# A change to a kernel

A Trainium2 kernel in raw Bass. Each change is traced through the code before it is run; then its result is given, and at the end why.

## The inputs

From the reference program:

~~~python
D_MODEL = 1024
BATCH = 1
SEQ = 512
DEPTH = 2
DEC_BATCH = 8
DEC_SEQ = 1
PAST_LEN = 1024
PAGE_SIZE = 128
F32 = jnp.float32
HEAD_DIM = 64
POOL_WINDOWS = (2, 4, 8, 16)
POOL_GROUPS = len(POOL_WINDOWS)
POOL_DIM = D_MODEL // 4
POOL_GROUP = POOL_DIM // POOL_GROUPS
POOL_BUF = max(POOL_WINDOWS) - 1
NSA_DIM = D_MODEL - POOL_DIM
NSA_HEADS = NSA_DIM // HEAD_DIM
NSA_KV_HEADS = 4
NSA_REP = NSA_HEADS // NSA_KV_HEADS
KV_DIM = NSA_KV_HEADS * HEAD_DIM
CMP_LEN = 32
CMP_STRIDE = 16
SLC_LEN = 64
SLC_TOP = 16
WINDOW = 512
QBLOCK = 128
IN_DIM_EVEN = POOL_DIM + NSA_DIM + 6 * KV_DIM + 3 * NSA_HEADS
RWKV_HEAD = 64
RWKV_HEADS = D_MODEL // RWKV_HEAD
DECAY_LORA = 64
AAA_LORA = 64
MV_LORA = 32
GATE_LORA = 128
LN_X_EPS = 64e-5
D_FF = 4 * D_MODEL
PLE_DIM = 256
RMS_EPS = 1e-6
N_EVEN = (DEPTH + 1) // 2
N_ODD = DEPTH // 2
NEG_INF = -1e30
SEL_BIG = 1e9
kernel_name = 'pool_nsa_rwkv7_hybrid_step'
~~~

The reference program's inputs, by name, type and shape:

~~~text
x_prompt: float32 [1, 512, 1024]
x_sample: float32 [8, 1, 1024]
cache_k: float32 [1, 80, 128, 2, 4, 64]
cache_v: float32 [1, 80, 128, 2, 4, 64]
page_table: int32 [8, 8]
state_win_k: float32 [1, 8, 512, 4, 64]
state_win_v: float32 [1, 8, 512, 4, 64]
state_pool: float32 [1, 8, 15, 256]
state_shift: float32 [1, 8, 1024]
state_wkv: float32 [1, 8, 16, 64, 64]
p_prompt: float32 [2, 1, 512, 256]
p_sample: float32 [2, 8, 1, 256]
norm_mix: float32 [2, 1024]
norm_mlp: float32 [2, 1024]
norm_ple: float32 [2, 1024]
mlp_w1: float32 [2, 1024, 4096]
mlp_w2: float32 [2, 4096, 1024]
ple_proj: float32 [2, 256, 1024]
ple_gate: float32 [2, 1024, 1024]
even_w_in: float32 [1, 1024, 2596]
even_w_out: float32 [1, 1024, 1024]
pool_w: float32 [1, 4, 64, 64]
pool_scale: float32 [1, 256]
q_gain: float32 [1, 64]
k_gain: float32 [1, 3, 64]
cmp_pe: float32 [1, 2, 32, 64]
cmp_w: float32 [1, 2, 32, 64, 64]
rwkv_mu: float32 [1, 6, 1024]
rwkv_wr: float32 [1, 1024, 1024]
rwkv_wk: float32 [1, 1024, 1024]
rwkv_wv: float32 [1, 1024, 1024]
rwkv_wo: float32 [1, 1024, 1024]
rwkv_w0: float32 [1, 1024]
rwkv_w1: float32 [1, 1024, 64]
rwkv_w2: float32 [1, 64, 1024]
rwkv_a0: float32 [1, 1024]
rwkv_a1: float32 [1, 1024, 64]
rwkv_a2: float32 [1, 64, 1024]
rwkv_v0: float32 [0, 1024]
rwkv_v1: float32 [0, 1024, 32]
rwkv_v2: float32 [0, 32, 1024]
rwkv_g1: float32 [1, 1024, 128]
rwkv_g2: float32 [1, 128, 1024]
rwkv_kk: float32 [1, 1024]
rwkv_ka: float32 [1, 1024]
rwkv_rk: float32 [1, 16, 64]
rwkv_lnw: float32 [1, 1024]
rwkv_lnb: float32 [1, 1024]
~~~

## The kernel

This version passes the check below. Parts that the changes do not touch are left out, as marked.

~~~python
import math
from contextlib import ExitStack
import numpy as np
import concourse.bass as bass
from concourse import mybir
F32 = mybir.dt.float32
F32R = mybir.dt.float32r
I32 = mybir.dt.int32
ALU = mybir.AluOpType
ACT = mybir.ActivationFunctionType
AX = mybir.AxisListType
D, SEQ, NS, PAST, PAGE = 1024, 512, 8, 1024, 128
T = SEQ + NS
HT = T // 2
KC = D // 128
HD, HEADS, GROUPS, REP = 64, 12, 4, 3
NQ = SEQ // 128
PAGES = PAST // PAGE
WIN = 512
CL, CS = 32, 16
NC_P = SEQ // CS - 1
NC_S = PAST // CS - 1
UW = 2048
RING = 4
HROWS = 20
# ... lines 26 to 29 left out
EPS = 1e-6
# ... lines 31 to 33 left out
V_PS, V_QG, V_KG = 152, 154, 155
NV = 158
C_SLC, C_NSLC, C_WIN, C_NWIN, C_CMP = 0, 1024, 1032, 1544, 1552
NCOL = C_CMP + NC_S
# ... lines 38 to 48 left out
def constants():
# ... lines 50 to 52 left out
    to_rows = (2 * np.arange(10)[None, :, None] + np.arange(128)[:, None, None] // 64
               == np.arange(HROWS)[None, None, :]).astype(np.float32)
    c["to_rows"] = to_rows
    c["from_rows"] = to_rows.transpose(2, 1, 0).copy()
    c["headones"] = np.kron(np.eye(2), np.ones((64, 64))).astype(np.float32)
# ... lines 58 to 82 left out
    b[:, C_CMP:] = -sl * (PAST - (CS * np.arange(NC_S) + CL - 1))[None, :]
# ... lines 84 to 103 left out
def build(nc, a, o):
    with ExitStack() as top:
        sb = lambda ctx, name, shape, dt=F32: ctx.enter_context(nc.sbuf_tensor(name, shape, dt))
        sem = lambda name: top.enter_context(nc.semaphore(name))
        P = top.enter_context(nc.psum_tensor("P", [128, 8, 512], F32))
        h = sb(top, "h", [128, KC, T])
        vec = sb(top, "vec", [128, NV])
# ... lines 111 to 113 left out
        headones = sb(top, "headones", [128, 128])
# ... lines 115 to 135 left out
        class Chain:
            def __init__(self, eng, s, key):
                self.eng, self.sem, self.key = eng, s, key
                state.setdefault(key, 0)
            def __call__(self, ins):
                state[self.key] += 1
                ins.then_inc(self.sem, 1)
                self.eng.wait_ge(self.sem, state[self.key])
# ... lines 144 to 231 left out
        def norm_dve(dve, step, i, dst, col, halves_of=None, n=0):
            dve.wait_ge(ssum_ready, i + 1)
            step(dve.tensor_scalar(halves(rstd[:, :]), P[:, 6:8, 0:HT], 1.0 / D, EPS, ALU.mult, ALU.add))
            dve.reciprocal(rstd[:, :], rstd[:, :]).then_inc(rvar_ready, 1)
            dve.wait_ge(rstd_ready, i + 1)
            for k in range(KC):
                dve.scalar_tensor_tensor(out=dst[:, k, :], in0=h[:, k, :], scalar=vec[:, col + k:col + k + 1],
# ... lines 239 to 244 left out
        def tail(layer, u0):
            HC = FF // 128 // 2
            with ExitStack() as ctx:
# ... lines 248 to 327 left out
                def _(dve):
                    step = Chain(dve, dve_step, "dve")
                    norm_dve(dve, step, n1, full, V_MLP + KC * layer, u, x_1)
                    for b, (up, t_up, down, t_down) in enumerate(halves_):
# ... lines 332 to 341 left out
                        for m in range(KC):
                            dve.wait_ge(tile_done, t_down + m + 1)
                            hv = halves(h[:, m, :])
                            dve.tensor_tensor(hv, hv, tile(t_down + m), ALU.add).then_inc(tile_free, 1)
# ... lines 346 to 349 left out
                    for m in range(KC):
# ... lines 351 to 354 left out
                        step(dve.tensor_tensor(h[:, m, :], h[:, m, :], full[:, m, :], ALU.add))
        def layer0():
            with ExitStack() as c0:
# ... lines 358 to 363 left out
                KCb = sb(c0, "KCb", [128, NS + 1, 2, NC_S])
# ... lines 365 to 374 left out
        def add_product(x, units, name):
            with ExitStack() as ctx:
# ... lines 377 to 380 left out
                with nc.Block(no_gpsimd_drain=True) as block:
# ... lines 382 to 398 left out
                    def _(dve):
                        for k in range(KC):
                            split_rest(dve, x0 + k, x[:, k, :], xs[0][:, k, :], xs[1][:, k, :])
                        for m in range(KC):
                            dve.wait_ge(tile_done, first + m + 1)
                            hv = halves(h[:, m, :])
                            dve.tensor_tensor(hv, hv, tile(first + m), ALU.add).then_inc(tile_free, 1)
        def project_in(xn, Z, gates):
            with ExitStack() as ctx:
# ... lines 408 to 411 left out
                zr = sb(ctx, "zr", [HROWS, T])
                to_rows = sb(ctx, "to_rows", [128, 10, HROWS])
                from_rows = sb(ctx, "from_rows", [HROWS, 10, 128])
# ... lines 415 to 432 left out
                with nc.Block(no_gpsimd_drain=True) as block:
# ... lines 434 to 437 left out
                    def _(sp):
                        for dst, src in ((wgl, "wgl"), (to_rows, "to_rows"), (from_rows, "from_rows")):
# ... lines 440 to 442 left out
                    def _(pe):
# ... lines 444 to 453 left out
                        for j in range(len(normed)):
                            pe.wait_ge(zsq_ready, j + 1)
                            for hf in range(2):
                                mm = pe.matmul(P[0:HROWS, 4 + hf, 0:HT], to_rows[:, j, :],
# ... lines 458 to 463 left out
                        for j in range(len(normed)):
                            if j >= 2:
                                pe.wait_ge(zb_read, j - 1)
                            for hf in range(2):
                                mm = pe.matmul(P[:, (6, 2)[j % 2] + hf, 0:HT], from_rows[:, j, :],
# ... lines 469 to 491 left out
                    def _(dve):
                        step = Chain(dve, dve_step, "dve")
                        norm_dve(dve, step, i, xn, V_MIX, xs, x0)
                        step(dve.tensor_scalar(qg[:, :], vec[:, V_QG:V_QG + 1], HD ** -0.5, None, ALU.mult))
                        dve.wait_ge(zss_ready, 1)
                        step(dve.tensor_scalar(halves(zr[:, :]), P[0:HROWS, 4:6, 0:HT], 1.0 / HD, EPS,
                                               ALU.mult, ALU.add))
                        dve.reciprocal(zr[:, :], zr[:, :]).then_inc(zvar_ready, 1)
                        for j, c in enumerate(normed):
                            dve.wait_ge(zb_done, j + 1)
                            col = V_KG + 1 + (j - 6) // 2
                            dve.scalar_tensor_tensor(out=halves(Z[:, c, :]), in0=halves(Z[:, c, :]),
                                                     scalar=qg[:, :] if j < 6 else vec[:, col:col + 1],
                                                     in1=P[:, (6, 2)[j % 2]:(6, 2)[j % 2] + 2, 0:HT],
                                                     op0=ALU.mult, op1=ALU.mult).then_inc(zb_read, 1)
        def pool_and_values(mix, Z, Vt, Vn):
            with ExitStack() as ctx:
# ... lines 509 to 526 left out
                with nc.Block(no_gpsimd_drain=True) as block:
# ... lines 528 to 570 left out
                    def _(dve):
# ... lines 572 to 578 left out
                        src = ext
                        for gi, w in enumerate(W):
                            dst = (wa, wb)[gi % 2]
                            step(dve.tensor_tensor(dst[:, :, w - 1:n], src[:, :, w - 1:n],
                                                   src[:, :, w // 2 - 1:n - w // 2], ALU.add))
                            c, r = gi // 2, slice(gi % 2 * 64, gi % 2 * 64 + 64)
                            step(dve.tensor_tensor(dev[r, c, 0:SEQ], dst[r, c, 15:n], inv[r, c, :], ALU.mult))
                            step(dve.tensor_reduce(psum_[r, c, :], past[r, c, :, 16 - w:15], AX.X, ALU.add))
                            src = dst
                        step(dve.tensor_tensor(dev[:, :, 0:SEQ], dev[:, :, 0:SEQ], Z[:, 0:2, 0:SEQ], ALU.subtract))
                        step(dve.tensor_tensor(psum_[:, :, :], psum_[:, :, :], Z[:, 0:2, SEQ:T], ALU.add))
                        for gi, w in enumerate(W):
                            c, r = gi // 2, slice(gi % 2 * 64, gi % 2 * 64 + 64)
                            mm = dve.scalar_tensor_tensor(out=dev[r, c, SEQ:T], in0=psum_[r, c, :], scalar=1.0 / w,
                                                          in1=Z[r, c, SEQ:T], op0=ALU.mult, op1=ALU.subtract)
                            step(mm)
                        dve.sem_inc(dev_ready, 1)
                        for c in range(2):
                            dve.wait_ge(pooled, c + 1)
                            b = (5, 0)[c]
                            step(dve.tensor_scalar(halves(mix[:, c, :]), P[:, b:b + 2, 0:HT],
                                                   vec[:, V_PS + c:V_PS + c + 1], None, ALU.mult))
        def compress_and_score(mix, Z, KCb, VCt, VCp, KB, pages):
            with ExitStack() as ctx:
                cw = sb(ctx, "cw", [128, 2, CL, 128])
                pe_ = sb(ctx, "pe_", [128, 2, CL])
                peb = sb(ctx, "peb", [128, 2])
                raw = [sb(ctx, "raw", [128, 3, 2, PAST]),
                       ring[:, 1:RING, :].rearrange("p r (g c) -> p r g c", g=2)]
                QA = sb(ctx, "QA", [128, 2, 64])
                spare = mix[:, 2:KC, :].rearrange("p k t -> p (k t)")
                kwin = [[spare[:, 0:WIN], spare[:, WIN:2 * WIN]], [spare[:, 2 * WIN:3 * WIN], rstd[:, 0:WIN]]]
                VCb = spare[:, 3 * WIN:3 * WIN + (NS + 1) * 2 * NC_S].rearrange("p (s g c) -> p s g c", s=NS + 1, g=2)
                QZ = Z[:, 0:2, :].rearrange("p k t -> p (k t)")[:, 0:1024].rearrange("p (g s c) -> p g s c", g=2, s=NS)
                rows_in = [sem(f"rows_in{i}") for i in range(2)]
                pages_in = sem("pages_in")
                cmp_done = sem("cmp_done")
                cmp_free = sem("cmp_free")
                scored = sem("scored")
                q_ready = sem("q_ready")
                peb_done = sem("peb_done")
                ksq_ready = sem("ksq_ready")
# ... lines 621 to 626 stand in the diff
                state["stage"] += 32
                landed = state["stage"]
                stored = state["stores"]
                state["stores"] += 32 * NS
# ... lines 631 to 638 stand in the diff
                        sp.dma_start(pages[:, :], a["page_table"]).then_inc(pages_in, 16)
                        sp.wait_ge(pages_in, 16)
                        for s in range(NS + 1):
                            if s < NS:
                                page = [sp.value_load(pages[0:1, s * PAGES + n:s * PAGES + n + 1], min_val=0,
                                                      max_val=a["rows"].shape[0] - 1) for n in range(PAGES)]
                                if s >= 2:
                                    sp.wait_ge(cmp_done, 2 * (s - 1))
                                    sp.wait_ge(stores, stored + 32 * (s - 1))
                                for n in range(PAGES):
                                    sp.dma_start(raw[s % 2][:, :, :, n * PAGE:(n + 1) * PAGE]
                                                 .rearrange("p k g c -> p (k g) c"), a["rows"][bass.ds(page[n], 1)]
                                                 .rearrange("o p k c -> p (o k) c")).then_inc(rows_in[s % 2], 16)
                                for g in range(2):
                                    sp.dma_start(kwin[s % 2][g], a["win_k"][s][:, g, :]).then_inc(rows_in[s % 2], 16)
                                if s == 0:
                                    sp.dma_start(pe_[:, :, :], a["cmp_pe"]).then_inc(stage_in, 16)
                                    sp.dma_start(cw[:, :, :, :], a["cmp_w"]).then_inc(stage_in, 16)
                            if s >= 1:
                                v = s - 1
# ... lines 659 to 664 stand in the diff
                        pe.wait_ge(q_ready, 1)
                        for s in range(NS + 1):
                            if s < NS:
                                pe.wait_ge(rows_in[s % 2], 16 * (PAGES + 2) * (s // 2 + 1))
                                for gp in range(2):
                                    kslc = raw[s % 2][:, 2, gp, :]
                                    for bank, keys in ((0, kslc[:, 0:512]), (1, kslc[:, 512:1024]),
                                                       (2, kwin[s % 2][gp])):
                                        mm = pe.matmul(P[64 * gp:64 * gp + 64, bank, :], QZ[:, gp, s, :], keys,
                                                       start=s == 0, stop=s == NS - 1)
                                mm.then_inc(scored, 1)
                                if s == 0:
                                    pe.wait_ge(stage_in, landed)
                                    for kv in range(2):
                                        for l in range(CL):
                                            mm = pe.matmul(P[:, 3, kv:kv + 1], cw[:, kv, l, :], pe_[:, kv, l:l + 1],
                                                           start=l == 0, stop=l == CL - 1)
                                    mm.then_inc(peb_done, 1)
                            for kv in range(2):
                                if s >= 2:
                                    pe.wait_ge(cmp_free, 2 * (s - 2) + kv + 1)
                                nc_, width = (NC_S, 2 * NC_S) if s < NS else (NC_P, 2 * NC_P)
                                for l in range(CL):
                                    rows = slice(l, l + CS * (nc_ - 1) + 1, CS)
                                    src = raw[s % 2][:, kv, :, rows] if s < NS else Z[:, KB(kv, 0):KB(kv, 0) + 2, rows]
                                    mm = pe.matmul(P[:, 4 + 2 * kv + s % 2, 0:width]
                                                   .rearrange("p (g c) -> p g c", g=2), cw[:, kv, l, :], src,
                                                   start=l == 0, stop=l == CL - 1)
# ... lines 693 to 702 stand in the diff
                            for s in range(NS):
                                pe.matmul(rows[:, 0:NC_S], QZ[:, gp, s, :], KCb[:, s, gp, :],
                                          start=s == 0, stop=s == NS - 1)
                            pe.matmul(rows[:, 64:72], QA[:, gp, :], Z[:, KB(2, gp), SEQ:T], start=True, stop=True)
                            pe.matmul(rows[:, 72:80], QA[:, gp, :], Z[:, KB(4, gp), SEQ:T], start=True, stop=True)
                        for s in range(NS):
                            for gp in range(2):
                                c = (2 * s + gp) * 128
                                mm = pe.transpose(P[0:NC_S, 4 + c // 512, c % 512:c % 512 + 128],
                                                  VCb[:, s, gp, :], ident[:, :])
                        mm.then_inc(vturned, 1)
                        pe.wait_ge(vct_copied, 2)
                        for j in range(4):
                            for gp in range(2):
                                mm = pe.matmul(P[32 * j:32 * j + 32, 4, gp * 128:(gp + 1) * 128],
                                               VCb[:, NS, gp, 0:32], ident[:, :], start=True, stop=True)
                        mm.then_inc(vturned, 1)
                    @block.scalar
                    def _(act):
                        act.wait_ge(cmp_free, 2 * NS + 2)
                        act.activation(sq, kflat, ACT.Square).then_inc(ksq_ready, 1)
                        act.wait_ge(kvar_ready, 1)
                        act.activation(kr, kr, ACT.Sqrt).then_inc(kroot_ready, 1)
                        act.wait_ge(vturned, 1)
                        for half in range(2):
                            act.activation(VCt[0:NC_S, 4 * half:4 * half + 4, :],
                                           P[0:NC_S, 4 + 2 * half:6 + 2 * half, :]
                                           .rearrange("p b (s d) -> p (b s) d", s=2),
                                           ACT.Copy).then_inc(vct_copied, 1)
                        act.wait_ge(vturned, 2)
                        act.activation(VCp[:, :], P[:, 4, 0:256], ACT.Copy).then_inc(vct_copied, 1)
                    @block.vector
                    def _(dve):
                        step = Chain(dve, dve_step, "dve")
                        step(dve.memset(QZ[:, :, :, :], 0.0))
                        step(dve.memset(QA[:, :, :], 0.0))
                        step(dve.memset(KCb[:, NS, :, :], 0.0))
                        step(dve.memset(VCb[:, NS, :, :], 0.0))
                        for gp in range(2):
                            for g2 in range(2):
                                r = slice(64 * g2, 64 * g2 + 64)
                                step(dve.tensor_copy(
                                    QA[r, gp, 32 * g2:32 * g2 + 24].rearrange("p (s r) -> p s r", r=REP),
                                    Z[r, 2 + 3 * gp:5 + 3 * gp, SEQ:T].rearrange("p r s -> p s r")))
                        for s in range(NS):
                            step(dve.tensor_copy(
                                QZ[:, :, s, :].rearrange("p g (h c) -> p g h c", h=2)[:, :, :, 3 * s:3 * s + 3],
                                QA[:, :, :].rearrange("p g (h c) -> p g h c", h=2)[:, :, :, 3 * s:3 * s + 3]))
                        dve.sem_inc(q_ready, 1)
                        dve.wait_ge(peb_done, 1)
                        step(dve.tensor_copy(peb[:, :], P[:, 3, 0:2]))
                        for s in range(NS + 1):
                            for kv, dst in ((0, KCb), (1, VCb)):
                                n = NC_S if s < NS else NC_P
                                dve.wait_ge(cmp_done, 2 * s + kv + 1)
                                dve.tensor_scalar(dst[:, s, :, 0:n],
# ... lines 759 to 769 stand in the diff
                S = sb(ctx, "S", [128, NCOL])
                bias = sb(ctx, "bias", [128, NCOL])
                samegs = sb(ctx, "samegs", [128, 128])
                blockno = sb(ctx, "blockno", [128, 14])
                own_sample = sb(ctx, "own_sample", [NS, 128])
                own_head = sb(ctx, "own_head", [128, HEADS])
                gall = sb(ctx, "gall", [128, HEADS, 3])
                grow = sb(ctx, "grow", [128, 3])
                PT = sb(ctx, "PT", [128, 15, 128])
                VB = 4
                vs = sb(ctx, "vs", [128, VB, PAGES, 256])
                vw = sb(ctx, "vw", [128, VB, WIN // 128, 256])
                osb = sb(ctx, "osb", [128, NS, HD])
                st = sb(ctx, "st", [128, 64])
                osb_zero = sem("osb_zero")
                osb_ready = sem("osb_ready")
                oturned = sem("oturned")
                stored = [sem(f"stored{i}") for i in range(2)]
                v_in = [sem(f"v_in{i}") for i in range(VB)]
                grow_done = sem("grow_done")
                mx_ready = sem("mx_ready")
                exp_done = sem("exp_done")
                pc_ready = sem("pc_ready")
                imp_done = sem("imp_done")
                p_ready = sem("p_ready")
                pturned = sem("pturned")
                pt_ready = sem("pt_ready")
                pv_done = sem("pv_done")
                state["stage"] += 80
                landed = state["stage"]
                BR = ((C_CMP, NCOL), (C_SLC, C_WIN), (C_WIN, C_CMP))
                PIECES = [(128 * t, 128) for t in range(8)] + [(C_WIN + 128 * t, 128) for t in range(4)] \
                    + [(C_CMP, NC_S), (C_NSLC, NS), (C_NWIN, NS)]
                def load_values(eng, s):
                    page = [eng.value_load(pages[0:1, s * PAGES + n:s * PAGES + n + 1], min_val=0,
                                           max_val=a["cv_slc"].shape[0] - 1) for n in range(PAGES)]
                    if s >= VB:
                        eng.wait_ge(pv_done, s - VB + 1)
                        eng.wait_ge(stored[s % 2], 16 * ((s - VB) // 2 + 1))
                    for n in range(PAGES):
# ... lines 810 to 815 stand in the diff
                    @block.sync
                    def _(sp):
# ... lines 818 to 825 stand in the diff
                    def _(pe):
                        pe.wait_ge(stage_in, landed)
                        pe.matmul(P[:, 5, 0:36], own_sample[:, :], gates[0:NS, NQ, :], start=True, stop=True)\
                          .then_inc(grow_done, 1)
                        pe.wait_ge(pc_ready, 1)
                        pe.matmul(P[:, 4, 0:NC_S], samegs[:, :], S[:, C_CMP:NCOL], start=True, stop=True)\
                          .then_inc(imp_done, 1)
                        pe.wait_ge(p_ready, 1)
                        for i, (c, n) in enumerate(PIECES):
                            mm = pe.transpose(P[0:n, 4 + i // 4, i % 4 * 128:i % 4 * 128 + 128], S[:, c:c + n],
                                              ident[:, :])
                        mm.then_inc(pturned, 1)
                        pe.wait_ge(pt_ready, 1)
                        for s in range(NS):
                            pe.wait_ge(v_in[s % VB], 16 * (PAGES + 1) * (s // VB + 1))
                            for g in range(GROUPS):
                                d = slice(64 * g, 64 * g + 64)
                                out = P[32 * g:32 * g + 3, 0, 64 * s:64 * s + 64]
                                for i in range(15):
                                    n = PIECES[i][1]
                                    v = vs[:, s % VB, i, d] if i < 8 else vw[:, s % VB, i - 8, d] if i < 12 \
                                        else VCt[0:n, s, d] if i == 12 else Vn[:, i - 13, d]
                                    mm = pe.matmul(out, PT[0:n, i, 32 * g + 3 * s:32 * g + 3 * s + 3], v,
                                                   start=i == 0, stop=i == 14)
                            mm.then_inc(pv_done, 1)
                        pe.wait_ge(osb_ready, 1)
                        own = ident[:, :].rearrange("p (a b c) -> p a b c", a=2, b=2)
                        for s in range(NS):
                            for g2 in range(2):
                                mm = pe.matmul(P[64 * g2:64 * g2 + 64, 1, 6 * s:6 * s + 6]
                                               .rearrange("p (a r) -> p a r", a=2), osb[:, s, :],
                                               own[:, :, g2, 0:REP], start=True, stop=True)
                        mm.then_inc(oturned, 1)
# ... lines 859 to 864 stand in the diff
                            act.activation(x, x, ACT.Exp, bias=st[:, b:b + 1], accum_out=st[:, 4 + b:5 + b])\
                               .then_inc(exp_done, 1)
                        act.wait_ge(pturned, 1)
                        step = Chain(act, act_step, "act")
                        step(act.activation(PT[:, 0:12, :], P[:, 4:7, :].rearrange("p b (i c) -> p (b i) c", i=4),
                                            ACT.Copy))
# ... lines 871 to 878 stand in the diff
                            r = slice(32 * g, 32 * g + REP)
                            step(act.activation(osb[r, :, :], P[r, 0, :].rearrange("p (s d) -> p s d", s=NS), ACT.Copy))
                        act.sem_inc(osb_ready, 1)
                    @block.vector
                    def _(dve):
                        step = Chain(dve, dve_step, "dve")
                        dve.memset(osb[:, :, :], 0.0).then_inc(osb_zero, 1)
                        dve.wait_ge(stage_in, landed)
                        add = lambda c, n, ps: step(dve.tensor_tensor(S[:, c:c + n], ps, bias[:, c:c + n], ALU.add))
                        add(C_CMP, NC_S, P[:, 3, 0:NC_S])
                        add(C_SLC, PAST, P[:, 0:2, :].rearrange("p b c -> p (b c)"))
                        add(C_NSLC, NS, P[:, 3, 64:72])
                        add(C_WIN, WIN, P[:, 2, :])
                        add(C_NWIN, NS, P[:, 3, 72:80])
                        def maximum(b):
                            dve.tensor_reduce(st[:, b:b + 1], S[:, BR[b][0]:BR[b][1]], AX.X, ALU.max, negate=True)\
                               .then_inc(mx_ready, 1)
                        def scale(b, gate):
                            c = st[:, 4 + b:5 + b]
                            step(dve.tensor_scalar(c, c, 1e-30, None, ALU.max))
                            step(dve.reciprocal(c, c))
                            if gate:
                                step(dve.tensor_tensor(c, c, grow[:, b:b + 1], ALU.mult))
                            x = S[:, BR[b][0]:BR[b][1]]
                            return dve.tensor_scalar(x, x, c, None, ALU.mult)
                        maximum(0)
                        dve.wait_ge(grow_done, 1)
                        step(dve.tensor_tensor(gall[:, :, :], P[:, 5, 0:36].rearrange("p (h b) -> p h b", b=3),
                                               own_head[:, :].unsqueeze(2).to_broadcast([128, HEADS, 3]), ALU.mult))
                        step(dve.tensor_reduce(grow[:, :], gall[:, :, :].rearrange("p h b -> p b h"), AX.X, ALU.add))
                        dve.wait_ge(exp_done, 1)
                        scale(0, False).then_inc(pc_ready, 1)
                        dve.wait_ge(imp_done, 1)
                        score, last = st[:, 16:30], st[:, 10:11]
                        step(dve.tensor_reduce(score, P[:, 4, 4:60].rearrange("p (b c) -> p b c", c=4), AX.X, ALU.add))
                        step(dve.tensor_tensor(score, score, P[:, 4, 3:56:4], ALU.add))
                        step(dve.tensor_reduce(st[:, 8:9], score, AX.X, ALU.min))
                        step(dve.tensor_scalar(score, score, st[:, 8:9], None, ALU.is_le))
                        step(dve.tensor_tensor(score, score, blockno[:, :], ALU.mult))
                        step(dve.tensor_reduce(last, score, AX.X, ALU.max))
                        step(dve.tensor_scalar(score, blockno[:, :], last, NEG, ALU.is_equal, ALU.mult))
                        sel = S[:, 64:960].rearrange("p (b c) -> p b c", b=14)
                        step(dve.tensor_tensor(sel, sel, score.unsqueeze(2).to_broadcast([128, 14, 64]), ALU.add))
# ... lines 922 to 932 left out
        def prompt_attention(mix, Z, gates, Vt, VCp, KCb, KB):
            with ExitStack() as ctx:
# ... lines 935 to 941 left out
                S = sb(ctx, "S_", [128, SB, 2, 512])
# ... lines 943 to 965 left out
                with nc.Block(no_gpsimd_drain=True) as block:
# ... lines 967 to 1068 left out
                    def _(dve):
# ... lines 1070 to 1073 left out
                        for g2 in range(2):
                            step(dve.tensor_tensor(flat(Pc, g2), P[:, 4 * g2:4 * g2 + 4, 0:192], flat(cbias, g2),
                                                   ALU.add))
# ... lines 1077 to 1084 left out
                        step(dve.tensor_reduce(sm, rows, AX.X, ALU.add))
# ... lines 1086 to 1096 left out
                        for u in range(NUN + 2):
                            if u < NUN:
# ... lines 1099 to 1104 left out
                                for b in range(2):
                                    mm = dve.scalar_tensor_tensor(
                                        out=S[:, u % SB, b, 0:n], in0=dist[:, 512 - n:512], scalar=slope,
                                        in1=P[:, u % 2 * 2 + b, 0:n], op0=ALU.mult, op1=ALU.add)
# ... lines 1109 to 1146 left out
        def mix_and_project(R, K, V, tw, ta, tg):
            with ExitStack() as ctx:
# ... lines 1149 to 1170 left out
                with nc.Block(no_gpsimd_drain=True) as block:
# ... lines 1172 to 1223 left out
                    def _(dve):
# ... lines 1225 to 1233 left out
                        for j, (mu, _) in enumerate(ORDER):
                            for k in range(KC):
# ... lines 1236 to 1239 left out
                                dve.scalar_tensor_tensor(out=xf[:, k % 2, :], in0=xx[:, k, :], scalar=vec[:, c:c + 1],
                                                         in1=xn[:, k, :], op0=ALU.mult, op1=ALU.add)\
# ... lines 1242 to 1246 left out
        def rates(R, K, L, A, N_, tw, ta):
            with ExitStack() as ctx:
                w2 = sb(ctx, "w2", [64, D])
                a2 = sb(ctx, "a2", [64, D])
                sq = sb(ctx, "sq2", [128, 2, T])
                s = sb(ctx, "s2", [128, T])
                inv = sb(ctx, "kkinv", [HROWS, T])
                to_rows = sb(ctx, "to_rows2", [128, 10, HROWS])
                from_rows = sb(ctx, "from_rows2", [HROWS, 10, 128])
# ... lines 1256 to 1267 left out
                with nc.Block(no_gpsimd_drain=True) as block:
                    @block.sync
                    def _(sp):
                        for dst, src in ((w2[:, :], "rwkv_w2"), (a2[:, :], "rwkv_a2"), (to_rows[:, :, :], "to_rows"),
                                         (from_rows[:, :, :], "from_rows")):
                            sp.dma_start(dst, a[src]).then_inc(stage_in, 16)
                    @block.gpsimd
                    def _(pool):
                        for m in range(KC):
                            c = V_KK + m
                            pool.tensor_tensor(N_[:, m, :], K[:, m, :], vec[:, c:c + 1].to_broadcast([128, T]),
# ... lines 1279 to 1284 left out
                    def _(pe):
                        def head_sums(m):
                            pe.wait_ge(kk_sq, m + 1)
                            for hf in range(2):
                                mm = pe.matmul(P[0:HROWS, 4 + hf, 0:HT], to_rows[:, m, :],
                                               sq[:, m % 2, hf * HT:(hf + 1) * HT], start=m == 0, stop=m == KC - 1)
# ... lines 1291 to 1306 left out
                        for m in range(KC):
                            if m >= 2:
                                pe.wait_ge(kb_read, m - 1)
                            for hf in range(2):
                                mm = pe.matmul(P[:, (6, 0)[m % 2] + hf, 0:HT], from_rows[:, m, :],
# ... lines 1312 to 1314 left out
                    def _(act):
                        for n in range(2 * KC):
# ... lines 1317 to 1319 left out
                            act.activation(halves(dst[:, m, :]), P[:, 2 * (n % 2):2 * (n % 2) + 2, 0:HT], ACT.Sigmoid,
                                           bias=vec[:, col + m:col + m + 1]).then_inc(lo_free, 1)
                            if n % 2:
# ... lines 1323 to 1326 left out
                                act.activation(sq[:, m % 2, :], N_[:, m, :], ACT.Square).then_inc(kk_sq, 1)
                        act.wait_ge(kk_used, KC)
                        act.activation(halves(inv[:, :]), P[0:HROWS, 4:6, 0:HT], ACT.Sqrt).then_inc(kk_root, 1)
                    @block.vector
                    def _(dve):
# ... lines 1332 to 1336 left out
                        for m in range(KC):
                            c = V_KA + m
                            dve.wait_ge(lo_free, KC + m + 1)
                            step(dve.tensor_scalar(s[:, :], A[:, m, :], 1.0, vec[:, c:c + 1], ALU.subtract, ALU.mult))
                            step(dve.scalar_tensor_tensor(out=K[:, m, :], in0=s[:, :], scalar=1.0, in1=K[:, m, :],
                                                          op0=ALU.add, op1=ALU.mult))
# ... lines 1343 to 1350 left out
        def chunks(R, K, V, L, A, N_):
            with ExitStack() as ctx:
# ... lines 1353 to 1375 left out
                S = sb(ctx, "S1", [128, KC, CH])
# ... lines 1377 to 1390 left out
                with nc.Block(no_gpsimd_drain=True) as block:
# ... lines 1392 to 1591 left out
                    def _(dve):
# ... lines 1593 to 1597 left out
                        def decays(c):
                            step(dve.memset(Ls[:, :, 0:1], 0.0))
                            step(dve.tensor_copy(Ls[:, :, 1:], L[:, :, c * CH:(c + 1) * CH]))
                            dve.tensor_tensor_scan(flat(Lc), flat(restart[:, :, :]), flat(Ls), 0.0,
                                                   ALU.mult, ALU.add).then_inc(ls_ready, 1)
# ... lines 1603 to 1626 left out
                        def tu_first(c):
# ... lines 1628 to 1632 left out
                            for hf in range(2):
                                dve.tensor_tensor(Um(hf), XL[:, e % 2, 4 * hf:4 * hf + 4, :],
                                                  ident2[:, :].unsqueeze(1).to_broadcast([128, 4, CH]), ALU.add)
                                dve.tensor_copy(Tm(hf)[:, :, 1::2],
                                                ident2[:, 1::2].unsqueeze(1).to_broadcast([128, 4, 32]))
                            for hf in range(2):
                                dve.wait_ge(y_done, tu_no(c, 0, hf))
                                dve.tensor_tensor(Tm(hf)[:, :, 0::2],
                                                  P[:, hf, 0:128].rearrange("p (n t) -> p n t", n=4),
                                                  ident2[:, 0::2].unsqueeze(1).to_broadcast([128, 4, 32]), ALU.add)\
                                   .then_inc(tu_ready, 1)
                        def tu(c, lv):
                            w = 1 << lv
                            for hf in range(2):
                                dve.wait_ge(tu_done, y_no(c, lv, hf))
                                dve.wait_ge(tu_ready, tu_no(c, lv - 1, hf))
                                if lv < LEV:
                                    x = TU[:, hf, 0:512 + 2 * w].rearrange("p (q c) -> p q c", q=2)[:, :, 0:256]
                                    x = x.rearrange("p q (m two w) -> p q m two w", two=2, w=w)[:, :, :, 0, :]
                                    dve.tensor_tensor(x, x, P[:, hf, 128:384].rearrange(
                                        "p (q m w) -> p q m w", q=2, w=w), ALU.add).then_inc(tu_ready, 1)
                                else:
                                    dve.tensor_tensor(Uf[:, 4 * hf:4 * hf + 4, 32:64], Um(hf)[:, :, 32:64],
                                                      P[:, hf, 256:384].rearrange("p (n t) -> p n t", n=4),
                                                      ALU.add).then_inc(tu_ready, 1)
                        def new_state(c):
                            dve.wait_ge(s_done, c + 1)
                            dve.wait_ge(o_done, c + 1)
                            step(dve.tensor_tensor(S[:, :, :], S[:, :, :],
                                                   P[:, 5, :].rearrange("p (n t) -> p n t", n=KC), ALU.add))
# ... lines 1663 to 1687 left out
        def sample_state(R, K, V, L, A, N_):
            with ExitStack() as ctx:
                ident2 = sb(ctx, "ident3", [128, 64])
                S = sb(ctx, "Ss", [128, NS, KC, HD])
                dg = sb(ctx, "dg", [128, NS, KC, HD])
                tmp = sb(ctx, "tmp", [128, NS, KC, HD])
# ... lines 1694 to 1703 left out
                with nc.Block(no_gpsimd_drain=True) as block:
# ... lines 1705 to 1713 left out
                    def _(pe):
                        for v in range(VECS):
                            for s in range(NS):
# ... lines 1717 to 1720 left out
                                pe.matmul(P[:, s, :], headones[:, :], dg[:, s, :, :].rearrange("p n j -> p (n j)"),
# ... lines 1722 to 1726 left out
                    def _(pool):
                        pool.wait_ge(stage_in, landed)
                        pool.wait_ge(dec_ready, 1)
                        for v, x in enumerate((N_, L, A, K, R)):
                            for s in range(NS):
                                if v:
                                    pool.wait_ge(spread, NS * (v - 1) + s + 1)
                                pool.tensor_tensor(dg[:, s, :, :],
                                                   ident2[:, :].unsqueeze(1).to_broadcast([128, KC, HD]),
                                                   x[:, :, SEQ + s:SEQ + s + 1].to_broadcast([128, KC, HD]),
                                                   ALU.mult).then_inc(dg_ready, 1)
                    @block.vector
                    def _(dve):
# ... lines 1740 to 1742 left out
                        for v in range(VECS):
                            for s in range(NS):
                                dve.wait_ge(spread, NS * v + s + 1)
                                x, y = S[:, s, :, :], tmp[:, s, :, :]
                                if v == 0:
                                    step(dve.tensor_tensor(y, x, ps(s), ALU.mult))
                                    mm = dve.tensor_reduce(sa[:, s, :], y, AX.X, ALU.add, negate=True)
                                elif v == 1:
                                    mm = dve.tensor_tensor(x, x, ps(s), ALU.mult)
                                elif v < 4:
                                    by = sa[:, s, :] if v == 2 else V[:, :, SEQ + s]
                                    step(dve.tensor_tensor(y, ps(s), by.unsqueeze(2).to_broadcast([128, KC, HD]),
                                                           ALU.mult))
                                    mm = dve.tensor_tensor(x, x, y, ALU.add)
                                else:
                                    step(dve.tensor_tensor(y, x, ps(s), ALU.mult))
                                    mm = dve.tensor_reduce(sa[:, s, :], y, AX.X, ALU.add)
# ... lines 1760 to 1764 left out
        def output(R, K, V, O, B, tg):
            with ExitStack() as ctx:
# ... lines 1767 to 1785 left out
                with nc.Block(no_gpsimd_drain=True) as block:
# ... lines 1787 to 1790 left out
                    def _(pool):
                        step = Chain(pool, rk_step, "rk")
                        for m in range(KC):
# ... lines 1794 to 1797 left out
                            pool.tensor_tensor(x, x, vec[:, V_RK + m:V_RK + m + 1].to_broadcast([128, T]), ALU.mult)\
                                .then_inc(rk_ready, 1)
                    @block.tensor
                    def _(pe):
# ... lines 1802 to 1806 left out
                        def mean(m):
                            if m:
                                pe.wait_ge(centred, m)
                            product(0, headones[:, :], O[:, m, :], mean_done)
                        def bonus(m):
# ... lines 1812 to 1814 left out
                            product(2, headones[:, :], rkv[:, m % 3, :], bonus_done)
# ... lines 1816 to 1819 left out
                        for m in range(KC):
# ... lines 1821 to 1823 left out
                            product(4, headones[:, :], csq[:, m % 3, :], var_done)
# ... lines 1825 to 1845 left out
                    def _(dve):
                        step = Chain(dve, dve_step, "dve")
                        sums = lambda bank: P[:, bank:bank + 2, 0:HT]
                        col = lambda c, m: vec[:, c + m:c + m + 1]
                        def centre(m):
                            x = O[:, m, :]
                            dve.wait_ge(mean_done, m + 1)
                            dve.scalar_tensor_tensor(out=halves(x), in0=sums(0), scalar=-1.0 / HD, in1=halves(x),
                                                     op0=ALU.mult, op1=ALU.add).then_inc(centred, 1)
# ... lines 1855 to 1859 left out
                        for m in range(KC):
                            r = rs[:, m % 2, :]
                            dve.wait_ge(var_done, m + 1)
                            dve.tensor_scalar(halves(r), sums(4), 1.0 / HD, 64e-5, ALU.mult, ALU.add)\
# ... lines 1864 to 1874 left out
                            step(dve.scalar_tensor_tensor(out=x, in0=x, scalar=col(V_LNB, m), in1=rkv[:, m % 3, :],
                                                          op0=ALU.add, op1=ALU.add))
                            dve.wait_ge(og_done, m + 1)
                            dve.tensor_tensor(halves(R[:, m, :]), halves(x), sums(6), ALU.mult).then_inc(gated, 1)
        with nc.Block(no_gpsimd_drain=True) as block:
            @block.sync
            def _(sp):
                sp.dma_start(h[:, :, :], a["x"]).then_inc(fixed_in, 16)
                sp.dma_start(vec[:, :], a["vec"]).then_inc(fixed_in, 16)
                sp.dma_start(ones[:, :], a["ones"]).then_inc(fixed_in, 16)
                sp.dma_start(ident[:, :], a["ident"]).then_inc(fixed_in, 16)
                sp.dma_start(headones[:, :], a["headones"]).then_inc(fixed_in, 16)
# ... lines 1887 to 1898 left out
def kernel(**inputs):
# ... lines 1900 to 1912 left out
    wq = w_in[:, 256:1024].reshape(D, HEADS, HD)[:, order].reshape(D, 768)
    w_big = np.concatenate([w_in[:, :256], wq, w_in[:, 1024:2560]], 1)
    w_out = x["even_w_out"][0]
    w_out = np.concatenate([w_out[:256], w_out[256:].reshape(HEADS, HD, D)[order].reshape(768, D)], 0)
# ... lines 1917 to 1925 left out
    vec = np.concatenate(
# ... lines 1927 to 1937 left out
    fmc = lambda c: c.reshape(-1, PAGE, 2, 2, HD).transpose(0, 3, 4, 2, 1).reshape(-1, 128, 2, PAGE)
    ws = x["state_win_v"][0].reshape(NS, WIN // 128, 128, 256).transpose(0, 2, 1, 3)
    wk = x["state_win_k"][0].reshape(NS, WIN, 2, 2, HD).transpose(0, 3, 4, 2, 1).reshape(NS, 128, 2, WIN)
    small = lambda w: w.reshape(KC, 128, -1).transpose(1, 0, 2)
    d = {
# ... lines 1943 to 1945 left out
        "vec": vec,
# ... lines 1947 to 1954 left out
        "win_k": wk, "win_v": ws,
# ... lines 1956 to 1958 left out
        "state_wkv": x["state_wkv"][0].reshape(NS, KC, 2, HD, HD).transpose(2, 3, 0, 1, 4).reshape(128, NS, KC, HD),
    }
    d.update(constants())
    outs = {
        "y": (128, KC, T), "kv": (128, 12, T), "pool_p": (128, 2, 15), "pool_s": (128, 2, NS, 15),
        "win_k": (NS, 128, 2, WIN), "win_v": (NS, 128, WIN // 128, 256), "shift": (128, KC, NS + 1),
        "wkv_p": (128, KC, HD), "wkv_s": (128, NS, KC, HD),
# ... lines 1966 to 1975 left out
    kv = r["kv"].reshape(2, HD, 6, 2, T).transpose(4, 2, 3, 0, 1).reshape(T, 6, GROUPS, HD)
    pair = lambda b, c, s: np.stack([kv[s, b], kv[s, c]], 1)
    pr, sa = slice(0, SEQ), slice(SEQ, T)
    wko = r["win_k"].reshape(NS, 2, HD, 2, WIN).transpose(0, 4, 3, 1, 2).reshape(NS, WIN, GROUPS, HD)
    wvo = r["win_v"].transpose(0, 2, 1, 3).reshape(NS, WIN, GROUPS, HD)
    shift = rows(r["shift"])
    return (
# ... lines 1983 to 1989 left out
        r["wkv_p"].reshape(2, HD, KC, HD).transpose(2, 0, 1, 3).reshape(1, 1, RH, HD, HD),
        r["wkv_s"].reshape(2, HD, NS, KC, HD).transpose(2, 3, 0, 1, 4).reshape(1, NS, RH, HD, HD),
    )
~~~

## The check

Each version is built for the chip and then run in the instruction-level simulator with its race detector on. The run must end, and the outputs must be finite and agree with the reference within bounds. A version can fail by a data race, a semaphore race, a deadlock, NaN or inf, wrong values, a read of memory that it has not written, or a refusal by the build. The simulator fills memory that was never written with NaN and refuses most reads of bytes that still belong to an earlier tile.

## Change 1, to the kernel above

~~~diff
--- before.py
+++ after.py
@@ -621,6 +621,8 @@
                 kss_ready = sem("kss_ready")
                 kvar_ready = sem("kvar_ready")
                 kroot_ready = sem("kroot_ready")
+                kspread = sem("kspread")
+                rows_const_in = sem("rows_const_in")
                 kc_ready = sem("kc_ready")
                 vturned = sem("vturned")
                 vct_copied = sem("vct_copied")
@@ -631,8 +633,11 @@
                 NK = (NS + 1) * 2 * NC_S
                 kflat = KCb[:, :, :, :].rearrange("p s g c -> p (s g c)")
                 sq = raw[0][:, 0, :, :].rearrange("p g c -> p (g c)")[:, 0:NK]
-                kr = raw[0][:, 1, :, :].rearrange("p g c -> p (g c)")[:, 0:NK]
-                N3 = NK // 3
+                NH = 2 * NC_S
+                kr = raw[0][0:HROWS, 1, 0, 0:NH]
+                to_rows = raw[0][:, 2, 0, 0:10 * HROWS].rearrange("p (j r) -> p j r", j=10)
+                from_rows = raw[1][0:HROWS, 1, :, :].rearrange("p g c -> p (g c)")[:, 0:1280]\
+                    .rearrange("p (j f) -> p j f", j=10)
                 with nc.Block(no_gpsimd_drain=True) as block:
                     @block.sync
                     def _(sp):
@@ -659,6 +664,9 @@
                                 sp.wait_ge(rows_in[v % 2], 16 * (PAGES + 2) * (v // 2 + 1))
                                 for g in range(2):
                                     sp.dma_start(o["win_k"][v][:, g, :], kwin[v % 2][g]).then_inc(stores, 16)
+                        sp.wait_ge(cmp_done, 2 * NS)
+                        sp.dma_start(to_rows, a["to_rows"]).then_inc(rows_const_in, 16)
+                        sp.dma_start(from_rows, a["from_rows"]).then_inc(rows_const_in, 16)
                         sp.wait_ge(stores, state["stores"])
                     @block.tensor
                     def _(pe):
@@ -693,10 +701,16 @@
                                 mm.then_inc(cmp_done, 1)
                         pe.wait_ge(ksq_ready, 1)
                         pe.wait_ge(cmp_free, 2 * NS + 2)
-                        for n in range(3):
-                            mm = pe.matmul(P[:, 4 + n, 0:N3], headones[:, :], sq[:, n * N3:(n + 1) * N3],
+                        pe.wait_ge(rows_const_in, 32)
+                        for s in range(NS + 1):
+                            mm = pe.matmul(P[0:HROWS, 4, 0:NH], to_rows[:, s, :], sq[:, s * NH:(s + 1) * NH],
+                                           start=s == 0, stop=s == NS)
+                        mm.then_inc(kss_ready, 1)
+                        pe.wait_ge(kroot_ready, 1)
+                        for s in range(NS + 1):
+                            mm = pe.matmul(P[:, 5 + s // 3, s % 3 * NH:(s % 3 + 1) * NH], from_rows[:, s, :], kr,
                                            start=True, stop=True)
-                        mm.then_inc(kss_ready, 1)
+                        mm.then_inc(kspread, 1)
                         pe.wait_ge(kc_ready, 1)
                         for gp in range(2):
                             rows = P[64 * gp:64 * gp + 64, 3, :]
@@ -759,11 +773,11 @@
                                                   P[:, 4 + 2 * kv + s % 2, 0:2 * n].rearrange("p (g c) -> p g c", g=2),
                                                   peb[:, kv:kv + 1], None, ALU.add).then_inc(cmp_free, 1)
                         dve.wait_ge(kss_ready, 1)
-                        step(dve.tensor_scalar(kr.rearrange("p (n c) -> p n c", n=3), P[:, 4:7, 0:N3],
-                                               1.0 / HD, EPS, ALU.mult, ALU.add))
+                        step(dve.tensor_scalar(kr, P[0:HROWS, 4, 0:NH], 1.0 / HD, EPS, ALU.mult, ALU.add))
                         dve.reciprocal(kr, kr).then_inc(kvar_ready, 1)
-                        dve.wait_ge(kroot_ready, 1)
-                        dve.scalar_tensor_tensor(out=kflat, in0=kflat, scalar=vec[:, V_KG:V_KG + 1], in1=kr,
+                        dve.wait_ge(kspread, 1)
+                        k3 = kflat.rearrange("p (b c) -> p b c", b=3)
+                        dve.scalar_tensor_tensor(out=k3, in0=k3, scalar=vec[:, V_KG:V_KG + 1], in1=P[:, 5:8, 0:3 * NH],
                                                  op0=ALU.mult, op1=ALU.mult).then_inc(kc_ready, 1)
         def sample_attention(mix, gates, Vn, VCt, pages):
             with ExitStack() as ctx:
@@ -810,6 +824,7 @@
                         eng.dma_start(vs[:, s % VB, n, :], a["cv_slc"][bass.ds(page[n], 1)]
                                       .rearrange("o p c -> (o p) c")).then_inc(v_in[s % VB], 16)
                     eng.dma_start(vw[:, s % VB, :, :], a["win_v"][s]).then_inc(v_in[s % VB], 16)
+                def store_window(eng, s):
                     eng.wait_ge(v_in[s % VB], 16 * (PAGES + 1) * (s // VB + 1))
                     eng.dma_start(o["win_v"][s], vw[:, s % VB, :, :]).then_inc(stored[s % 2], 16)
                 with nc.Block(no_gpsimd_drain=True) as block:
@@ -818,8 +833,11 @@
                         for dst, src in ((bias[:, :], "sbias"), (samegs[:, :], "samegs"), (blockno[:, :], "blockno"),
                                          (own_sample[:, :], "own_sample"), (own_head[:, :], "own_head")):
                             sp.dma_start(dst, a[src]).then_inc(stage_in, 16)
-                        for s in range(0, NS, 2):
+                        for s in range(0, NS, VB):
                             load_values(sp, s)
+                            load_values(sp, s + 2)
+                            store_window(sp, s)
+                            store_window(sp, s + 2)
                         for p in range(2):
                             sp.wait_ge(stored[p], 16 * NS // 2)
                     @block.tensor
@@ -859,6 +877,7 @@
                     @block.scalar
                     def _(act):
                         load_values(act, 1)
+                        load_values(act, 3)
                         for i, b in enumerate((0, 1, 2)):
                             act.wait_ge(mx_ready, i + 1)
                             x = S[:, BR[b][0]:BR[b][1]]
@@ -871,8 +890,12 @@
                         step(act.activation(PT[0:NC_S, 12, :], P[0:NC_S, 7, 0:128], ACT.Copy))
                         act.activation(PT[0:NS, 13:15, :], P[0:NS, 7, 128:384].rearrange("p (b c) -> p b c", b=2),
                                        ACT.Copy).then_inc(pt_ready, 1)
-                        for s in range(3, NS, 2):
+                        for s in (1, 3):
+                            store_window(act, s)
+                        for s in (5, 7):
                             load_values(act, s)
+                        for s in (5, 7):
+                            store_window(act, s)
                         act.wait_ge(pv_done, NS)
                         act.wait_ge(osb_zero, 1)
                         for g in range(GROUPS):
~~~

### Trace

**1. The hunks, in order.**
- Two semaphores, `kspread` and `rows_const_in`, are added.
- `kr` shrinks to `raw[0][0:20, 1, 0, 0:126]`. `to_rows` is an alias in `raw[0][:, 2]`, and `from_rows` one in `raw[1][0:20, 1]` (ring storage). `N3` goes and `NH = 126` comes.
- SP gains two DMAs after `cmp_done >= 16`.
- PE: three `headones` matmuls into banks 4-6 become nine accumulating ones into `P[0:20, 4, 0:126]`, then nine spreading ones into banks 5-7.
- DVE: the row step runs on 20 partitions, and the last multiply reads `P[:, 5:8, 0:378]`.
- `load_values` is split and `store_window` is new. SP runs them in groups of two samples.
- ACT loads 1 and 3 first, stores 1 and 3 after `pt_ready`, then loads 5 and 7, then stores them.

**2. Shapes and numbers.** `NC_S` = 1024/16-1 = 63, so `NH` = 126 and `NK` = 9·126 = 1134. `sq` takes 1134 of 2048 columns of `raw[0][:, 0]`. `to_rows` takes 200 of 1024 columns. `from_rows` takes 1280 of the 2048 columns of one ring slot, split 10 by 128. `constants()` builds `to_rows` as (128, 10, 20), and `transpose(2, 1, 0)` gives (20, 10, 128). Both DMAs match. `a["rows"]` already lands in both `raw[0]` (F32) and `raw[1]` on the same SP queue, so one dtype fits both. `sq`, `kr` and `to_rows` lie at indices 0, 1 and 2 of `raw[0]` and do not overlap.

**3. Can the constants overwrite keys still being read?** PE increments `cmp_done` twice per `s`, 18 in all. `sp.wait_ge(cmp_done, 2 * NS)` asks for 16, met after `s=7, kv=1`. The last reads of `raw[0]` are at `s=6` (scores from index 2, compression from 0 and 1), and of `raw[1]` at `s=7`. Trip `s=8` reads `Z`. The scored matmuls of `s=7` precede its compression on PE, and the Trainium skill's TensorE page says matmuls start and complete in program order. Earlier DMA writes into both buffers were waited for by PE through `rows_in`. The window stores read `kwin`, in `mix` and `rstd`. The aliasing is safe.

**4. Are the constants present at first use?** PE has `pe.wait_ge(rows_const_in, 32)`, and exactly two DMAs add 16 each, so only full completion meets it. SP reaches them after the store of `v=7`, which needs `rows_in`, and after `cmp_done >= 16`, which PE gives without needing SP again. There is no cycle.

**5. The sums.** Trip `s` adds `sq[:, 126s:126s+126]` through `to_rows[:, s, :]`, which sends partition half `h` to row `2s+h`. `s=0` fills rows 0-1, `s=4` rows 8-9 and `s=8` rows 16-17. `start=s == 0` covers the same 20 partitions and 126 columns as the rest. Rows 18-19 get zero. Is `sq` written everywhere? `KCb[:, NS]` is memset before its 31 columns per group are filled, so columns 31-62 hold zero. ACT squares after `cmp_free >= 18`, and PE waits for `ksq_ready`.

Bank 4 last held `s=8, kv=0`, read by DVE before `cmp_free` reached 18. PE waits for 18, so there is no collision.

**6. The row chain.** DVE waits `kss_ready`, which the ninth matmul increments. `step(...)` waits out the write of `kr` before `reciprocal`, then `kvar_ready`, ACT Sqrt and `kroot_ready` follow. DVE's operand is PSUM to SBUF at start partition 0, which is legal. Rows 18-19 become sqrt(1/1e-6) = 1000, finite, and are multiplied by zeros of `from_rows` for `s <= 8`.

**7. The spread.** PE waits `kroot_ready`. K is 20 and both operands start at partition 0. The output `P[:, 5 + s // 3, s % 3 * 126 ...]` gives bank 5 columns 0:126 at `s=0`, bank 6 columns 126:252 at `s=4`, and bank 7 columns 252:378 at `s=8`. Does a repeated `start=True` in a bank lose earlier columns? The skill's PSUM page says `first_mm` clears bits and not data. Nothing accumulates here, so the columns stay. DVE's earlier reads of banks 5-7 are covered by `cmp_free`.

**8. The multiply.** `k3` is [128, 3, 378]. Block `b` holds samples 3b to 3b+2, the ones in bank 5+b. `kspread` is incremented by the last matmul, and matmuls finish in order. Only `in1` is in PSUM. ACT's reading of `kflat` precedes DVE's writing by `ksq_ready` → PE → `kspread`. DVE's own earlier writes to `KCb` are complete by the path `cmp_free` → PE → `kss_ready`. The removed wait on `kroot_ready` is implied by `kspread`. The transposes that reuse banks 4-7 follow `pe.wait_ge(kc_ready, 1)`, after DVE's read.

**9. SP in `sample_attention`.** The order is load 0, load 2, store 0, store 2, load 4, load 6, store 4, store 6. Store 0 waits `v_in[0] >= 144`, and only load 0 has been issued on it. Load 4 waits `pv_done >= 1` and `stored[0] >= 16`. Load 6 waits `pv_done >= 3` and `stored[0] >= 32`, with only stores 0 and 2 issued, so that wait is exact. Store 4 waits `v_in[0] >= 288`. At the end SP waits 64 on each `stored`.

**10. Is load 4's wait ambiguous?** Stores 0 and 2 may both be in flight on `stored[0]`, and 16 could mix their increments. The skill's DMA page warns of this for chip completions. Under the old order stores 0 and 2 were also both issued before load 4, with no wait on `stored[0]` between them. The new order removes only the load between the stores, bringing them closer in time. Whether the detector counts the mix depends on how it orders two DMAs of one queue, which the printed code does not settle. This stays a residual risk. On load 6 the exposure has shrunk.

**11. ACT.** Loads 1 and 3 need no slot wait. After `pt_ready` come store 1 and store 3. Load 5 waits `pv_done >= 2` and `stored[1] >= 16`, with the same residual as step 10. Load 7 waits `pv_done >= 4` and `stored[1] >= 32`, exact. Stores 5 and 7 follow.

Can this lock? PE needs only `pt_ready` and loads 0-3 for `s=0..3`, all issued earlier. That gives `pv_done` 4, which frees loads 4, 5, 6 and 7. Store 5 waits on load 5 alone. `osb` copies wait `pv_done >= 8` after every load is issued. Each `v_in[i]` is fed from one queue, and its second load comes only after PE has consumed the first. There is no cycle.

**12. Space and semaphores.** No SBUF is added. Two semaphores are added, and the kernel's total cannot be formed from the printed lines.

**13. Weighing.** The riskiest new access is the constants landing in `raw[0]` and `raw[1]`, closed by `sp.wait_ge(cmp_done, 2 * NS)` and `pe.wait_ge(rows_const_in, 32)`. The algebra, banks and counts agree. What remains is the shared count on `stored`, whose shape predates the change. The forecast is a pass, with a semaphore race as the main alternative.

Verdict before the run: it passes the check (chance of passing: 81 in 100).

### Result

The version failed with a semaphore race.

~~~text
SemaphoreRace: SP (I-25756) waits for semaphore $154 stored0 >= 16, which can be met by SP (I-3707) (incremented it to 16) and also by SP (I-3709) (incremented it to 32): on hardware the wait may pass after either.
~~~

## Trying a fix

Step 10 found it: `stored0 >= 16` is load 4's wait, I-3707 is likely store 0 and I-3709 store 2, now with no load's completion between them. Step 11's load 5 repeats it on `stored[1]`. Waiting for both issued stores, 32, leaves no uncounted increment in flight.

~~~diff
--- before.py
+++ after.py
@@ -820,5 +820,5 @@
                     if s >= VB:
                         eng.wait_ge(pv_done, s - VB + 1)
-                        eng.wait_ge(stored[s % 2], 16 * ((s - VB) // 2 + 1))
+                        eng.wait_ge(stored[s % 2], 16 * (VB // 2) * (s // VB))
                     for n in range(PAGES):
                         eng.dma_start(vs[:, s % VB, n, :], a["cv_slc"][bass.ds(page[n], 1)]
~~~

For `s` = 4 to 7 the wait becomes 32, which needs both issued stores of that parity; the next increments come after it in program order. Loads 4 and 5 now also need stores 2 and 3, which wait only on loads already issued, so no cycle appears. The final 64 and the semaphore count stay. The remaining risk is a fault elsewhere in the change that this race hid. Chance of passing: 88 in 100.

The patched version passed the check.

The run confirms that waiting for 32 clears the race; the patched version was not run on a chip. The patch cures the ambiguity with more order than needed: load 4 also waits for store 2, whose slot it does not touch, which gives up that overlap. ACT's load 5 gets the same mending, proven only jointly. "no load's completion between them" is too strong: store 2 still waits for load 2, now issued before store 0.

## Why change 1 failed

An increment that a `>=` wait does not count is safe if ordered after the wait or after the counted increments. Formerly the second rule protected load 4: load 2 was issued after store 0, and store 2 waited for load 2. The Trainium skill's DMA page warns of the rest: completions of two DMAs in flight on one semaphore can mix.

On a chip the count is equally ambiguous. Damage would need load 4 to overwrite `vw[:, 0]` while store 0 still reads it. The DMA page says a later descriptor's completion implies that earlier ones on the same engine queue have finished reading, which may shield this same-queue pair. Harm is therefore unclear, and not run.

The trace in hindsight. Step 10 found the right wait and count, then played them down to a residual risk. It said the old order had both stores issued "with no wait on `stored[0]` between them" and that "The new order removes only the load between the stores". That load was the protection: store 2 waited for `v_in[2]` >= 144, a count that only a load issued after store 0 could complete.

By the DMA page, each engine's increment is strongly ordered after its earlier writes across queues. The 128-partition transfers use 16 engines, so that full count implied store 0 and its increments had landed. That the checker credits the same path is likely, inferred from the earlier pass.

The two printed orders, with `v_in` traced back to issue, show the loss. Step 11 carries the same error to ACT, where loads 1 and 3 are both issued before store 1. The message does not report that pair; the patched version covers it too. Step 13's "predates the change" holds for the shared count, but not for the ambiguity. Step 10's "On load 6 the exposure has shrunk" is false: in the old order store 4 waited for load 4, which was issued after store 2, so there was no exposure to shrink.

To carry over. When DMAs are regrouped, for each intermediate wait on a shared completion semaphore, list the increments that the wait does not count and check that each is still ordered after the wait or after the increments it counts. A wait on another DMA, issued between the two, may have given that order.
